# A change to a kernel

A Trainium2 kernel in Tile. Each change is traced through the code before it is run; then its result is given, and at the end why.

## The inputs

From the reference program:

~~~python
D_MODEL = 1024
BATCH = 1
SEQ = 512
DEPTH = 2
CHUNK = 64
EPS = 1e-6
GMLP_BLOCK = 128
A_HEADS = 4
A_WIDTH = D_MODEL // 2
A_HEAD_DIM = A_WIDTH // A_HEADS
POOL_WINDOWS = (2, 4, 8, 16)
B_GROUPS = len(POOL_WINDOWS)
B_WIDTH = D_MODEL // 2
B_GROUP_DIM = B_WIDTH // B_GROUPS
AB_IN_WIDTH = 2 * A_WIDTH + B_WIDTH
AB_OUT_WIDTH = A_WIDTH + B_WIDTH
RWKV_HEAD_DIM = 64
RWKV_HEADS = D_MODEL // RWKV_HEAD_DIM
DECAY_RANK = max(32, round(1.8 * D_MODEL ** 0.5 / 32) * 32)
AAA_RANK = max(32, round(1.8 * D_MODEL ** 0.5 / 32) * 32)
MV_RANK = max(32, round(1.3 * D_MODEL ** 0.5 / 32) * 32)
GATE_RANK = max(32, round(0.6 * D_MODEL ** 0.8 / 32) * 32)
GN_EPS = 64e-5
FFN_HIDDEN = ((8 * D_MODEL // 3 + 255) // 256) * 256
N_EVEN = (DEPTH + 1) // 2
N_ODD = DEPTH // 2
DEPTH_2 = 1
D_MIX = D_MODEL
D_NSA = D_MIX // 2
D_CONV = D_MIX - D_NSA
HEAD_DIM = 64
N_HEADS = D_NSA // HEAD_DIM
N_KV = 2
REP = N_HEADS // N_KV
KV_W = N_KV * HEAD_DIM
N_GATES = 3 * N_HEADS
def setup_inputs(seed=0):
    out = dict(first_inputs(seed))
    for name, value in second_inputs(seed + 1).items():
        if name != "x":
            out[name + "_2"] = value
    return out
def setup_inputs(seed=0):
    import zlib
    import numpy as np
    out = dict(_drawn_inputs(seed))
    spreads = {}
    factors = {'sgu_gain': 3.825,
     'rwkv_w1': 8.0,
     'rwkv_w2': 8.0,
     'rwkv_ln_b': 4.003,
     'pe_cmp_k_2': 4.028,
     'rwkv_a0': 2.742,
     'rwkv_a1': 3.071,
     'rwkv_a2': 3.057,
     'rwkv_k_k': 3.025,
     'rwkv_ln_w': 2.761}
    for name, (base, spread) in spreads.items():
        noise = np.random.default_rng([zlib.crc32(name.encode()), seed]).standard_normal(out[name].shape)
        drawn = base * np.exp(spread * noise) if base else spread * noise
        out[name] = jnp.asarray(drawn.astype(out[name].dtype))
    for name, factor in factors.items():
        out[name] = (out[name] * factor).astype(out[name].dtype)
    return out
~~~

## The kernel

This version passes the check below. Parts that the changes do not touch are left out, as marked.

~~~python
import numpy as np
from contextlib import ExitStack
import concourse.bass as bass
import concourse.tile as tile
from concourse import mybir
from concourse._compat import with_exitstack
F32 = mybir.dt.float32
F32R = mybir.dt.float32r
AF = mybir.ActivationFunctionType
OP = mybir.AluOpType
PSUM = bass.MemoryType.PSUM
T = 512
D = 1024
KT = 8
# ... lines 15 to 29 left out
C_MASK, C_BLK, C_SEL, C_RST, NCST = 128, 256, 384, 512, 1024
def _pack(inp):
# ... lines 32 to 50 left out
    a["ro"] = _blocks(g["rwkv_w_o"][0])
    a["rw1"] = _ktiles(g["rwkv_w1"][0])
# ... lines 53 to 64 stand in the diff
    a["nq"] = blk[0:4]
    a["nkc"], a["nvc"], a["nks"], a["nkw"] = blk[4], blk[5], blk[6], blk[8]
    vg = np.concatenate([w[:, 896:1024], w[:, 1152:1304]], 1)
# ... lines 68 to 87 left out
    vecs = [("mix0", g["mix_norm"][0]), ("mix1", g["mix_norm"][1]), ("ffn0", g["ffn_norm"][0]),
# ... lines 89 to 105 left out
    pc = np.ones((128, 64), np.float32)
    for gi in range(4):
        win = 2 ** (gi + 1)
        pc[:, 16 * gi:16 * gi + win] = win / np.minimum(np.arange(win) + 1, win)
# ... lines 110 to 116 stand in the diff
    s = np.arange(1024)[None, :]
    a["selT"] = np.ascontiguousarray(np.arange(16)[:, None] == s // 64).astype(np.float32)
    return a
class Kernel:
    def __init__(self, ctx, tc, aps, dbg=None):
# ... lines 122 to 124 left out
        self.const = P("const")
        self.ring = P("ring")
        self.main = P("main")
        self.tmp = P("tmp")
        self.ps = P("ps", space=PSUM)
        self.drampool = P("drampool", space=bass.MemoryType.DRAM)
        self.plan = []
        self.n_load = self.n_split = self.n_get = 0
        self.loaded, self.splits = {}, {}
    NRAW, NSPL = 4, 2
# ... lines 135 to 158 stand in the diff
        self._ahead()
        r = self.splits.pop(self.n_get)
        self.n_get += 1
        return r
    def mm3(self, ps, w, x, start, stop, swap=False):
        mm = self.nc.tensor.matmul
        (wh, wl), (xh, xl) = w, x
        mm(ps, wh, xh, start=start, stop=False)
        mm(ps, wh, xl, start=False, stop=False)
        mm(ps, wl, xh, start=False, stop=stop)
    def psum(self, name="mm", bufs=4):
        return self.ps.tile([128, 512], F32, name=name, tag=name, bufs=bufs)
    def t512(self, name, bufs=2, pool=None):
        return (pool or self.tmp).tile([128, 512], F32, name=name, tag=name, bufs=bufs)
    def vec(self, name, i, n=1):
        v, o = VOFF[name]
        return self.vecs[v][:, o + i:o + i + n]
    def xtile(self, slot):
        return self.main.tile([128, 2, 512], F32R, name=f"X{slot}", tag=f"X{slot}")
    def xparts(self, x):
        return x[:, 0, :], x[:, 1, :]
    def split_scaled(self, src, g, slot):
        nc = self.nc
        x = self.xtile(slot)
        nc.scalar.activation(x[:, 0, :], src, AF.Copy, scale=g)
        nc.vector.scalar_tensor_tensor(x[:, 1, :], src, g, x[:, 0, :].bitcast(F32), OP.mult, OP.subtract)
        return x
    def split(self, src, slot):
        nc = self.nc
        x = self.xtile(slot)
# ... lines 189 to 219 stand in the diff
        c = src.shape[1]
        v = self.tmp.tile([128, 8], F32, name="v_" + name, tag="nv")
        r = self.tmp.tile([128, 8], F32, name="r_" + name, tag="nr", bufs=2)
        s = self.tmp.tile([128, 8], F32, name="s_" + name, tag="ns")
# ... lines 224 to 227 left out
        return r
    def stat_cols(self, i=0):
# ... lines 230 to 275 stand in the diff
        nc, a = self.nc, self.a
# ... lines 277 to 293 stand in the diff
            for k in range(KT):
                X.append(self.split_scaled(self.H[:, k, :], self.vec("mix0", k), k))
                self.stat_add(self.H[:, k, :])
            U = pool.tile([128, 4, 512], F32, name="U")
# ... lines 298 to 310 stand in the diff
                for i in range(2):
                    k = 2 * p + i
                    c = slice(i * 512, (i + 1) * 512)
# ... lines 314 to 323 stand in the diff
                nc.vector.scalar_tensor_tensor(V[:, j, :], V[:, j, :], vr[:, j:j + 1], sg, OP.mult, OP.mult)
            def ev_p(gi, ps):
                z = self.t512("z", 2, pool)
                nc.vector.tensor_tensor(z, ps, st["rb"], OP.mult)
# ... lines 328 to 333 left out
                nc.vector.tensor_tensor(cur[:, 0:s], cur[:, 0:s], pcnt[:, 16 * gi:16 * gi + s], OP.mult)
                pd = self.t512("pd", 2, pool)
                nc.vector.scalar_tensor_tensor(pd, cur, 1.0 / s, z, OP.mult, OP.subtract)
                po = self.psum("aux", 4)
# ... lines 338 to 362 stand in the diff
            self.add(a[f"fg{l}"][b])
            self.add(a[f"fu{l}"][b])
# ... lines 365 to 367 left out
    def ffn(self, l):
        nc = self.nc
        X = [self.split_scaled(self.H[:, k, :], self.vec(f"ffn{l}", k), k) for k in range(KT)]
        with self.tc.tile_pool(name=f"ffn{l}", bufs=1) as pool:
            Z = [pool.tile([128, 2, 512], F32R, name=f"Z{i}") for i in range(FT)]
            st = {}
            def ev(b, ps):
# ... lines 375 to 378 left out
                    nc.vector.tensor_tensor(t, ps, st["rb"], OP.mult)
# ... lines 380 to 389 left out
            def ev_d(b, ps):
                h = self.H[:, b, :]
                t = self.t512("t0", 3)
                nc.vector.tensor_tensor(t, ps, st["rb"], OP.mult)
                nc.vector.tensor_tensor(h, h, t, OP.add)
                self.stat_add(h)
                if l:
                    self.stat_add(h, self.vec("final", b), 1)
            self.linear(Z, FT, ev_d, 8)
            if l:
# ... lines 400 to 411 stand in the diff
        self.add(a["rg2"][0])
        self.add(a["rg2"][1])
        for b in range(8):
            self.add(a["ro"][b])
    def pump(self, n):
# ... lines 417 to 422 stand in the diff
        KAP = float(np.exp(-0.5))
        es = ExitStack()
# ... lines 425 to 436 stand in the diff
            nc.vector.scalar_tensor_tensor(hn[:, k, 1:513], self.H[:, k, :], self.vec("mix1", k), rb, OP.mult, OP.mult)
        Hs = dram.tile([128, KT, T], F32, name="Hs")
        nc.gpsimd.dma_start(Hs, self.H)
        def mix(i):
            X = []
            for k in range(KT):
                x = self.t512("t0", 3)
                m = self.vec("mu", 8 * i + k)
                nc.scalar.activation(x, hn[:, k, 1:513], AF.Copy, scale=omu[:, 8 * i + k:8 * i + k + 1])
                nc.vector.scalar_tensor_tensor(x, hn[:, k, 0:512], m, x, OP.mult, OP.add)
                xt = self.xtile(k)
                nc.scalar.copy(xt[:, 0, :], x)
                nc.gpsimd.tensor_tensor(xt[:, 1, :], x, xt[:, 0, :].bitcast(F32), OP.subtract)
                X.append(xt)
            return X
        AR = pool.tile([128, 8, 2, 8, 64], F32, name="AR")
        BK = pool.tile([128, 8, 8, 2, 64], F32, name="BK")
# ... lines 454 to 492 stand in the diff
        nc.scalar.copy(inv[:, 0, :], cr)
        nc.vector.tensor_tensor(inv[:, 1, :], cr, inv[:, 0, :].bitcast(F32), OP.subtract)
        MT = self.main.tile([128, 64, 64], F32, name="MT", tag="H")
# ... lines 496 to 515 stand in the diff
        def mab(b):
            ps = self.psum("aux", 4)
# ... lines 518 to 525 left out
            for e in range(2):
                q = 64 * e
                nc.scalar.copy(MT[q:q + 32, 8 * b:8 * b + 8, :], pv[q:q + 32])
                q += 32
                nc.scalar.copy(MT[q:q + 32, 8 * b:8 * b + 8, 0:32], pv[q:q + 32, :, 0:32])
# ... lines 531 to 545 stand in the diff
        Dm = pool.tile([128, 2, 32, 32], F32, name="Dm", tag="pt", bufs=2)
        Tm = pool.tile([128, 2, 32, 32], F32, name="Tm", tag="pt", bufs=2)
        from collections import deque
        self.bg = deque()
        do = self.bg.append
        for j in range(2):
            do(lambda j=j: nc.vector.transpose(Dm[:, j], MT[:, 32 * j:32 * j + 32, 0:32].rearrange("p l t -> p t l")))
        nc.gpsimd.memset(Tm, 0.0)
# ... lines 554 to 560 stand in the diff
            nc.vector.tensor_tensor(Tm[:, :, s + 1:, 0:s + 1], Tm[:, :, s + 1:, 0:s + 1], o, OP.add)
# ... lines 562 to 602 left out
        st = {}
# ... lines 604 to 616 left out
        def pre_t(c):
            st["BK", c] = X4(4 + c % 2, [128, 8, 128], "BKt")
            st["UV", c] = X4(6 + c % 2, [128, 16, 64], "UV")
            for g in range(2):
# ... lines 621 to 634 stand in the diff
            return st["M", c][h % 2][:, h // 2, :]
        heads = [(h, h // 2, h % 2, slice(64 * (h % 2), 64 * (h % 2) + 64)) for h in range(16)]
        def z2step(c):
            st["Z2"] = ps = self.psum("aux", 4)
# ... lines 639 to 672 left out
        def ystep(c):
# ... lines 674 to 676 left out
            for h, b, e, r in heads:
                mm(pv[r, b, :], st["UV", c][:, h, :], M(c, h)[:, 64:128], start=True, stop=c == 0)
# ... lines 679 to 745 stand in the diff
        def ev_o(b, ps):
            h = self.H[:, b, :]
# ... lines 748 to 751 left out
        self.const2 = self.ctx.enter_context(tc.tile_pool(name="const2", bufs=1))
        self.vecs["vec2"] = self.const2.tile(list(a["vec2"].shape), F32, name="vecs2")
# ... lines 754 to 760 left out
    def bridge(self):
        nc = self.nc
        small = lambda n: self.const2.tile([128, 8], F32, name=n)
        gg = small("gg")
        nc.vector.tensor_tensor(gg, self.vec("final", 0, 8), self.vec("npre", 0, 8), OP.mult)
        self.X = [self.split_scaled(self.H[:, k, :], gg[:, k:k + 1], k) for k in range(KT)]
# ... lines 767 to 775 left out
        self.rc = rc = small("rc")
        nc.vector.tensor_tensor(rc[:, 0:4], r1[:, 0:4], r2[:, 0:4], OP.mult)
        self.rb = self.spread(rc)
# ... lines 779 to 813 left out
    def nsa(self):
        nc, a, tc = self.nc, self.a, self.tc
        mm = nc.tensor.matmul
        X, rb, rc = self.X, self.rb, self.rc
# ... lines 818 to 826 left out
        for i in range(8):
            nc.gpsimd.dma_start(TB[16 * i:16 * i + 16],
                                bass.AP(tensor=self.wdram.tensor, offset=self.wdram.offset + 127 - 16 * i,
                                        ap=[[8191, 16], [1024, 8], [1, 512]]))
        XC = {}
        for w in range(2):
# ... lines 833 to 839 stand in the diff
                xf = pool.tile([128, 16, 2, 32], F32, name="xf", tag="P", bufs=2)
# ... lines 841 to 859 left out
        KS = pool.tile([128, 2, 2, 2, 512], F32R, name="KS")
        for br in range(2):
            def ev_k(ps, br=br):
                t = self.t512("t0", 3)
                nc.vector.tensor_tensor(t, ps, rb, OP.mult)
                for gi in range(2):
                    r, o = slice(64 * gi, 64 * gi + 64), slice(64 - 64 * gi, 128 - 64 * gi)
                    hi, lo = KS[:, br, gi, 0, :], KS[:, br, gi, 1, :]
# ... lines 868 to 872 left out
        VP = pool.tile([128, 2, 4, 2, 320], F32R, name="VP")
# ... lines 874 to 877 left out
        for n in (3, 3, 2):
            hi, lo = self.get()
            for i in range(n):
                c = slice(280 * i, 280 * i + 280)
                for j in range(4):
                    tk = slice(j * 128, (j + 1) * 128)
                    self.mm3(pv[j][:, 0:280], (X[k][:, 0, tk], X[k][:, 1, tk]), (hi[:, c], lo[:, c]), k == 0, k == 7)
                k += 1
        for j in range(4):
# ... lines 887 to 890 left out
            hi, lo = (VP[:, i, j, :, 64:320].rearrange("p b (g d) -> p b g d", g=2)[:, :, :, 0:64] for i in range(2))
            nc.scalar.copy(hi, t4)
            nc.vector.tensor_tensor(lo, t4, hi.bitcast(F32), OP.subtract)
        HT = []
        for w in range(2):
            ps = self.psum("aux", 4)
            for p in range(4):
                hi, lo = self.get()
                for i in range(4):
                    ki = 4 * p + i
                    c, x = slice(256 * i, 256 * i + 256), slice(64 * ki, 64 * ki + 64)
                    self.mm3(ps[:64, 0:256], (XC[w][:, 0, x], XC[w][:, 1, x]), (hi[:, c], lo[:, c]), ki == 0, ki == 15)
            h = self.t512("t0", 3)
            nc.scalar.activation(h[:64, 0:256], ps[:64, 0:256], AF.Gelu_apprx_tanh)
# ... lines 905 to 911 stand in the diff
        ps = self.psum("aux", 4)
        for i in range(2):
            mm(ps[:, 0:64], k2[:, i, :], HT[0][:, i, :], start=i == 0, stop=i == 1)
# ... lines 915 to 918 left out
        ps = self.psum("aux", 4)
        for gi in range(2):
# ... lines 921 to 924 left out
        for gi in range(2):
            for r in range(4):
                pp, e = divmod(r, 2)
                q, d = slice(32 * r, 32 * r + 32), slice(64 * e, 64 * e + 64)
                src = ps[q, 64 * gi:64 * gi + 64]
# ... lines 930 to 936 stand in the diff
        def ev_cv(b, ps):
            i, j = divmod(b, 3)
            t = self.t512("t0", 3)
            nc.vector.tensor_tensor(t, ps, rb, OP.mult)
            p = cx[i % 2]
            if j == 0:
                st["c"] = t
# ... lines 944 to 950 stand in the diff
        CB = pool.tile([128, 8, 4, 32], F32, name="CB", tag="P", bufs=2)
# ... lines 952 to 958 left out
        for hf in range(2):
            ps = self.psum("aux", 4)
            pv = ps.rearrange("p (q h n) -> p q h n", q=2, h=8)
            for i in range(2):
                qt = 2 * hf + i
                for h in range(8):
                    gi = h // 4
# ... lines 966 to 972 left out
        nc.scalar.activation(zc, zc, AF.Exp, scale=-1.0)
# ... lines 974 to 980 left out
        for gi in range(2):
# ... lines 982 to 989 left out
        O = pool.tile([128, 4, 512], F32, name="O", tag="XC1")
        off = [0, 128, 384, 768]
        def s_part(u):
            h, br = divmod(u, 2)
            gi = h // 4
# ... lines 995 to 1027 left out
        def v_part(u, Ts):
            h, br = divmod(u, 2)
            pr, e = divmod(h, 2)
            gi = h // 4
# ... lines 1032 to 1048 left out
        Y = [self.split(O[:, i, :], i) for i in range(4)] + [self.split(CO[:, i, :], 4 + i) for i in range(4)]
# ... lines 1050 to 1052 left out
        def ev_o(b, ps):
            nc.scalar.copy(yb[:, b, :], ps)
            self.stat_add(ps)
        self.linear(Y, KT, ev_o, 8)
        rbp = self.stat_end()[1]
        self.stat_start()
# ... lines 1059 to 1065 stand in the diff
        nc = self.nc
        nc.scalar.activation(y, p[:, 2:514], AF.Copy, scale=self.vec(w, 2 * n + i))
        nc.vector.scalar_tensor_tensor(y, p[:, 1:513], self.vec(w, n + i), y, OP.mult, OP.add)
# ... lines 1069 to 1077 left out
    def ffn2(self):
        nc = self.nc
        X = [self.split_scaled(self.H[:, k, :], self.vec("fpre", k), k) for k in range(KT)]
        with self.tc.tile_pool(name="ffn2", bufs=1) as pool:
# ... lines 1082 to 1085 left out
            st = {}
            def ev(b, ps):
# ... lines 1088 to 1090 left out
                nc.vector.tensor_tensor(p[:, 2:514], ps, st["rb"], OP.mult)
# ... lines 1092 to 1104 left out
            def ev_d(b, ps):
# ... lines 1106 to 1108 left out
                ys.append(y)
            self.linear(Z, FT, ev_d, 8)
            rb = self.stat_end()[1]
# ... lines 1112 to 1118 stand in the diff
        self.plan_ffn(0)
        self.plan_rwkv()
        self.plan_ffn(1)
# ... lines 1122 to 1129 stand in the diff
        self.ffn(0)
        self.out("h0", self.H)
# ... lines 1132 to 1162 left out
~~~

## The check

Each version is built for the chip and then run in the instruction-level simulator with its race detector on. The run must end, and the outputs must be finite and agree with the reference within bounds. A version can fail by a data race, a semaphore race, a deadlock, NaN or inf, wrong values, a read of memory that it has not written, or a refusal by the build. The simulator fills memory that was never written with NaN and refuses most reads of bytes that still belong to an earlier tile. Tile gives a tile its slot at its first write; tiles of one tag take their slots in the order in which the code first writes them, while other ready work may be reordered; a deadlock over slots is found when the kernel is built.

## Change 1, to the kernel above

~~~diff
--- before.py
+++ after.py
@@ -53,12 +53,12 @@
     a["ra1"] = _ktiles(g["rwkv_a1"][0])
     a["rg1a"] = _ktiles(g["rwkv_g1"][0][:, :128])
     a["rg1b"] = _ktiles(g["rwkv_g1"][0][:, 128:])
-    a["rw2"] = np.ascontiguousarray(g["rwkv_w2"][0])
-    a["ra2"] = np.ascontiguousarray(g["rwkv_a2"][0])
+    a["rw2"] = np.tile(g["rwkv_w2"][0], (2, 1))
+    a["ra2"] = np.tile(g["rwkv_a2"][0], (2, 1))
     g2 = np.zeros((2, 128, 2, 512), np.float32)
     for i in range(2):
         g2[i, :, 0] = g["rwkv_g2"][0][:128, 512 * i:512 * i + 512]
-        g2[i, :32, 1] = g["rwkv_g2"][0][128:, 512 * i:512 * i + 512]
+        g2[i, 64:96, 1] = g["rwkv_g2"][0][128:, 512 * i:512 * i + 512]
     a["rg2"] = g2.reshape(2, 128, 1024)
     w = g["w_in_2"][0]
     blk = _blocks(w[:, :1280])
@@ -110,7 +110,7 @@
     a["pcnt"] = pc
     p, f = np.arange(128)[:, None], np.arange(128)[None, :]
     c[:, C_MASK:C_MASK + 128] = np.where(f < 64, p % 64 < f, p % 64 <= f - 64)
-    c[:, C_BLK:C_BLK + 128] = (p // 64 == f // 64) / 64.0
+    c[:, C_BLK:C_BLK + 128] = (p == f) - (p // 64 == f // 64) / 64.0
     c[:, C_SEL:C_SEL + 128] = f % 16 == 2 * (f // 16) + p // 64
     c[:, C_RST:C_RST + 512] = np.arange(512)[None, :] % 64 > 0
     a["cst"] = c
@@ -135,24 +135,31 @@
     def out(self, name, ap):
         if name in self.dbg:
             self.nc.gpsimd.dma_start(self.dbg[name], ap)
-    def add(self, ap):
-        self.plan.append(ap)
+    def add(self, ap, prep=None):
+        self.plan.append((ap, prep))
+    def _load(self):
+        ap = self.plan[self.n_load][0]
+        p, f = ap.shape
+        raw = self.ring.tile([128, 1024], F32, name="raw", tag="raw", bufs=self.NRAW)
+        self.nc.sync.dma_start(raw[:p, :f], ap)
+        self.loaded[self.n_load] = raw[:p, :f]
+        self.n_load += 1
     def _ahead(self):
         nc = self.nc
         while self.n_split < min(self.n_get + self.NSPL, len(self.plan)):
-            while self.n_load < min(self.n_split + self.NRAW, len(self.plan)):
-                ap = self.plan[self.n_load]
-                p, f = ap.shape
-                raw = self.ring.tile([128, 1024], F32, name="raw", tag="raw", bufs=self.NRAW)
-                nc.sync.dma_start(raw[:p, :f], ap)
-                self.loaded[self.n_load] = raw
-                self.n_load += 1
-            p, f = self.plan[self.n_split].shape
+            near = self.plan[self.n_split:self.n_split + self.NRAW + 1]
+            ahead = self.NRAW - any(prep is not None for _, prep in near)
+            while self.n_load < min(self.n_split + ahead, len(self.plan)):
+                self._load()
+            prep = self.plan[self.n_split][1]
             raw = self.loaded.pop(self.n_split)
+            if prep:
+                raw = prep(raw)
+            p, f = raw.shape
             hi = self.ring.tile([128, 1024], F32R, name="whi", tag="whi", bufs=self.NSPL)
             lo = self.ring.tile([128, 1024], F32R, name="wlo", tag="wlo", bufs=self.NSPL)
-            nc.scalar.copy(hi[:p, :f], raw[:p, :f])
-            nc.vector.tensor_tensor(lo[:p, :f], raw[:p, :f], hi[:p, :f].bitcast(F32), OP.subtract)
+            nc.scalar.copy(hi[:p, :f], raw)
+            nc.vector.tensor_tensor(lo[:p, :f], raw, hi[:p, :f].bitcast(F32), OP.subtract)
             self.splits[self.n_split] = (hi, lo)
             self.n_split += 1
     def get(self):
@@ -189,31 +196,37 @@
         nc.scalar.copy(x[:, 0, :], src)
         nc.vector.tensor_tensor(x[:, 1, :], src, x[:, 0, :].bitcast(F32), OP.subtract)
         return x
-    def linear(self, xs, kts, evac, nblk, width=128):
+    def linear(self, xs, kts, evac, nblk, width=128, order=None):
         for b in range(nblk):
             ps = self.psum()
             done = 0
             while done < kts:
                 hi, lo = self.get()
-                for i in range(min(8, kts - done)):
+                for n in range(min(8, kts - done)):
+                    i = order[n] if order else n
                     k = done + i
                     c = slice(i * width, (i + 1) * width)
-                    self.mm3(ps[:width, :], (hi[:, c], lo[:, c]), self.xparts(xs[k]), k == 0, k == kts - 1)
+                    self.mm3(ps[:width, :], (hi[:, c], lo[:, c]), self.xparts(xs[k]), done + n == 0,
+                             done + n == kts - 1)
                 done += min(8, kts - done)
             evac(b, ps)
     def stat_start(self, n=1):
         self.acc = [self.tmp.tile([128, 512], F32, name="acc", tag="acc", bufs=1) if i == 0 else
                     self.t512("acc2", 1, self.phase) for i in range(n)]
         self.acc_n = [0] * n
+        self.last = [None] * n
     def stat_add(self, src, g=1.0, i=0):
         nc = self.nc
         acc = self.acc[i]
         if self.acc_n[i] == 0:
             nc.scalar.activation(acc, src, AF.Square, scale=g)
         else:
-            sq = self.t512("sq")
+            sq = self.t512("sq", 3)
             nc.scalar.activation(sq, src, AF.Square, scale=g)
-            nc.gpsimd.tensor_tensor(acc, acc, sq, OP.add)
+            if self.acc_n[i] < KT - 1:
+                nc.gpsimd.tensor_tensor(acc, acc, sq, OP.add)
+            else:
+                self.last[i] = sq
         self.acc_n[i] += 1
     def rsqrt_cols(self, src, n, eps, name):
         nc = self.nc
@@ -230,46 +243,53 @@
         nc = self.nc
         ps = self.psum("aux", 4)
         for j in range(4):
-            nc.tensor.matmul(ps[:, j:j + 1], self.acc[i][:, j * 128:(j + 1) * 128], self.ones[:, 0:1],
-                             start=True, stop=True)
+            for x in (self.acc[i], self.last[i]):
+                nc.tensor.matmul(ps[:, j:j + 1], x[:, j * 128:(j + 1) * 128], self.ones[:, 0:1],
+                                 start=x is self.acc[i], stop=x is not self.acc[i])
         return ps[:, 0:4]
-    def spread(self, rc, bufs=1):
+    def spread(self, rc, bufs=1, shift=False):
         nc = self.nc
-        dg = self.t512("sq").rearrange("p (a b) -> p a b", a=4)
+        dg = self.t512("sq", 3).rearrange("p (a b) -> p a b", a=4)
         nc.vector.tensor_tensor(dg, self.ident[:, None, :].to_broadcast([128, 4, 128]),
                                 rc[:, 0:4, None].to_broadcast([128, 4, 128]), OP.mult)
         ps = self.psum("aux", 4)
         nc.tensor.matmul(ps, self.ones, dg.rearrange("p a b -> p (a b)"), start=True, stop=True)
-        rb = self.tmp.tile([128, 512], F32, name="rb", tag="rb", bufs=bufs)
-        nc.scalar.copy(rb, ps)
-        return rb
-    def stat_end(self):
+        rb = self.tmp.tile([128, 514], F32, name="rb", tag="rb", bufs=bufs)
+        if shift:
+            nc.gpsimd.memset(rb[:, 0:1], 0.0)
+        nc.scalar.copy(rb[:, 1:513], ps)
+        return rb if shift else rb[:, 1:513]
+    def stat_end(self, shift=False):
         rc = self.rsqrt_cols(self.stat_cols(), D, EPS, "n")
-        return rc, self.spread(rc)
+        return rc, self.spread(rc, shift=shift)
     def consts(self):
         nc, a = self.nc, self.a
         self.H = self.main.tile([128, KT, T], F32, name="H")
+        self.vecs = {"vec": self.const.tile(list(a["vec"].shape), F32, name="vecs")}
+        nc.gpsimd.dma_start(self.vecs["vec"], a["vec"])
         for k in range(KT):
             nc.sync.dma_start(self.H[:, k, :], a["xT"][k])
-        self.vecs = {"vec": self.const.tile(list(a["vec"].shape), F32, name="vecs")}
-        nc.scalar.dma_start(self.vecs["vec"], a["vec"])
+            if k < 1:
+                self._load()
         cst = self.const.tile(list(a["cst"].shape), F32, name="cst")
-        nc.scalar.dma_start(cst, a["cst"])
+        nc.gpsimd.dma_start(cst, a["cst"])
         self.ident = cst[:, 0:128]
         self.mask = cst[:, C_MASK:C_MASK + 128]
-        self.blk = cst[:, C_BLK:C_BLK + 128]
+        self.cen = cst[:, C_BLK:C_BLK + 128]
         self.sel = cst[:, C_SEL:C_SEL + 128].rearrange("p (b h) -> p b h", b=8)
         self.rst = cst[:, C_RST:C_RST + 512]
         self.ones = self.const.tile([128, 128], F32, name="ones")
         nc.vector.memset(self.ones, 1.0)
+        self.omu = self.const.tile([128, 48], F32, name="omu")
+        nc.vector.tensor_scalar(self.omu, self.vec("mu", 0, 48), -1.0, 1.0, OP.mult, OP.add)
     def plan_mixer0(self):
         a = self.a
-        for b in range(4):
-            self.add(a["win_u"][b])
         for p in range(4):
             self.add(a["win_v"][:, p * 1024:(p + 1) * 1024])
         for b in range(4):
             self.add(a["win_p"][b])
+        for b in range(4):
+            self.add(a["win_u"][b])
         for b in range(8):
             self.add(a["wout"][b])
     def mixer0(self):
@@ -277,17 +297,17 @@
         with ExitStack() as es:
             pool = es.enter_context(self.tc.tile_pool(name="m0", bufs=1))
             sw = pool.tile([128, 4, 128], F32, name="sw")
-            nc.scalar.dma_start(sw, a["sguw"])
+            nc.gpsimd.dma_start(sw, a["sguw"])
             pw = pool.tile([128, 4, 128], F32, name="pw")
-            nc.scalar.dma_start(pw, a["poolw"])
+            nc.gpsimd.dma_start(pw, a["poolw"])
             sb = pool.tile([128, 4, 128], F32, name="sb")
-            nc.scalar.dma_start(sb, bass.AP(tensor=a["sgub"].tensor, offset=a["sgub"].offset,
+            nc.gpsimd.dma_start(sb, bass.AP(tensor=a["sgub"].tensor, offset=a["sgub"].offset,
                                             ap=[[0, 128], [128, 4], [1, 128]]))
             sg = pool.tile([128, 512], F32, name="sg")
-            nc.scalar.dma_start(sg, bass.AP(tensor=a["sgug"].tensor, offset=a["sgug"].offset,
+            nc.gpsimd.dma_start(sg, bass.AP(tensor=a["sgug"].tensor, offset=a["sgug"].offset,
                                             ap=[[0, 128], [1, 512]]))
             pcnt = pool.tile([128, 64], F32, name="pcnt")
-            nc.scalar.dma_start(pcnt, a["pcnt"])
+            nc.gpsimd.dma_start(pcnt, a["pcnt"])
             nc.gpsimd.memset(sw[64:128, :, 0:64], 0.0)
             X = []
             self.stat_start()
@@ -298,13 +318,6 @@
             V = pool.tile([128, 4, 512], F32, name="V")
             YB = pool.tile([128, 4, 512], F32, name="YB")
             st = {}
-            def ev_u(b, ps):
-                if b == 0:
-                    st["rc"], st["rb"] = self.stat_end()
-                t = self.t512("t0", 3)
-                nc.vector.tensor_tensor(t, ps, st["rb"], OP.mult)
-                nc.scalar.activation(U[:, b, :], t, AF.Gelu)
-            self.linear(X, KT, ev_u, 4)
             pv = [self.psum() for _ in range(4)]
             for p in range(4):
                 hi, lo = self.get()
@@ -314,10 +327,11 @@
                     for j in range(4):
                         tk = slice(j * 128, (j + 1) * 128)
                         self.mm3(pv[j], (X[k][:, 0, tk], X[k][:, 1, tk]), (hi[:, c], lo[:, c]), k == 0, k == KT - 1)
+            st["rc"], st["rb"] = self.stat_end()
             vs = pool.tile([128, 4], F32, name="vs")
             for j in range(4):
                 nc.scalar.activation(V[:, j, :], pv[j], AF.Gelu, scale=st["rc"][:, j:j + 1])
-                sq = self.t512("sq")
+                sq = self.t512("sq", 3)
                 nc.scalar.activation(sq, V[:, j, :], AF.Square, accum_out=vs[:, j:j + 1])
             vr = self.rsqrt_cols(vs, 512, EPS, "v")
             for j in range(4):
@@ -338,25 +352,28 @@
                 nc.tensor.matmul(po, pw[:, gi, :], pd, start=True, stop=True)
                 nc.scalar.activation(YB[:, gi, :], po, AF.Copy, scale=self.vec("pools", gi))
             self.linear(X, KT, ev_p, 4)
-            Y = []
-            for h in range(4):
-                ps = self.psum("aux", 4)
+            def ev_u(h, ps):
+                t = self.t512("t0", 3)
+                nc.vector.tensor_tensor(t, ps, st["rb"], OP.mult)
+                nc.scalar.activation(U[:, h, :], t, AF.Gelu)
+                pm = self.psum("aux", 4)
                 for n in range(4):
-                    nc.tensor.matmul(ps[:, n * 128:(n + 1) * 128], V[:, n, h * 128:(h + 1) * 128], sw[:, h, :],
+                    nc.tensor.matmul(pm[:, n * 128:(n + 1) * 128], V[:, n, h * 128:(h + 1) * 128], sw[:, h, :],
                                      start=True, stop=True)
                 t = self.t512("t0", 3)
-                nc.vector.tensor_tensor(t.rearrange("p (a b) -> p a b", a=4), ps.rearrange("p (a b) -> p a b", a=4),
+                nc.vector.tensor_tensor(t.rearrange("p (a b) -> p a b", a=4), pm.rearrange("p (a b) -> p a b", a=4),
                                         sb[:, h:h + 1, :].to_broadcast([128, 4, 128]), OP.add)
-                nc.vector.tensor_tensor(t, t, U[:, h, :], OP.mult)
-                Y.append(self.split(t, h))
-            for gi in range(4):
-                Y.append(self.split(YB[:, gi, :], 4 + gi))
+                nc.vector.tensor_tensor(U[:, h, :], t, U[:, h, :], OP.mult)
+            self.linear(X, KT, ev_u, 4)
+            Y = {}
+            for k in (4, 5, 6, 7, 0, 1, 2, 3):
+                Y[k] = self.split(YB[:, k - 4, :] if k > 3 else U[:, k, :], k)
             self.stat_start()
             def ev_o(b, ps):
                 h = self.H[:, b, :]
                 nc.vector.tensor_tensor(h, h, ps, OP.add)
                 self.stat_add(h)
-            self.linear(Y, KT, ev_o, 8)
+            self.linear(Y, KT, ev_o, 8, order=(4, 5, 6, 7, 0, 1, 2, 3))
     def plan_ffn(self, l):
         a = self.a
         for b in range(FT):
@@ -400,12 +417,13 @@
                 self.bridge()
     def plan_rwkv(self):
         a = self.a
-        self.add(a["rw1"])
+        self.add(a["rw1"], lambda r: self.prep_mu(r, 1, 64, (0, 1)))
+        self.add(a["ra1"], lambda r: self.prep_mu(r, 4, 64, (0, 1)))
         self.add(a["rw2"])
-        self.add(a["ra1"])
         self.add(a["ra2"])
-        self.add(a["rg1a"])
-        self.add(a["rg1b"])
+        self.add(a["rg1a"], lambda r: self.prep_mu(r, 5, 128, (0,)))
+        self.add(a["rg1a"], lambda r: self.prep_mu(r, 5, 128, (1,)))
+        self.add(a["rg1b"], lambda r: self.prep_mu(r, 5, 32, (0, 1)))
         for n in ("rk", "rr", "rv"):
             for b in range(8):
                 self.add(a[n][b])
@@ -417,6 +435,14 @@
         for _ in range(n):
             if self.bg:
                 self.bg.popleft()()
+    def prep_mu(self, raw, i, n, which):
+        t = self.ring.tile([128, 1024], F32, name="wmu", tag="raw", bufs=self.NRAW)
+        t = t[:, :8 * n * len(which)].rearrange("p (k s n) -> p k s n", k=8, n=n)
+        for j, w in enumerate(which):
+            m = (self.omu if w == 0 else self.vec("mu", 0, 48))[:, 8 * i:8 * i + 8]
+            self.nc.vector.tensor_tensor(t[:, :, j, :], raw.rearrange("p (k n) -> p k n", k=8),
+                                         m[:, :, None].to_broadcast([128, 8, n]), OP.mult)
+        return t.rearrange("p k s n -> p (k s n)")
     def rwkv(self):
         nc, a, tc = self.nc, self.a, self.tc
         mm = nc.tensor.matmul
@@ -425,12 +451,19 @@
         pool = es.enter_context(tc.tile_pool(name="rw", bufs=1))
         dram = es.enter_context(tc.tile_pool(name="rwd", bufs=1, space=bass.MemoryType.DRAM))
         selT = pool.tile([128, 2048], F32, name="selT", tag="pt", bufs=2)
-        nc.scalar.dma_start(selT[:16, 0:1024], a["selT"])
-        selTr = pool.tile([16, 8, 128], F32R, name="selTr")
-        nc.scalar.copy(selTr.rearrange("p b f -> p (b f)"), selT[:16, 0:1024])
-        omu = pool.tile([128, 48], F32, name="omu")
-        nc.vector.tensor_scalar(omu, self.vec("mu", 0, 48), -1.0, 1.0, OP.mult, OP.add)
-        rb = self.stat_end()[1]
+        selTr = pool.tile([48, 8, 128], F32R, name="selTr")
+        for q in (0, 32):
+            nc.scalar.dma_start(selT[q:q + 16, 0:1024], a["selT"])
+            nc.scalar.copy(selTr[q:q + 16].rearrange("p b f -> p (b f)"), selT[q:q + 16, 0:1024])
+        small = pool.tile([128, 2, 512], F32R, name="small")
+        omu = self.omu
+        nka = pool.tile([128, 8], F32, name="nka")
+        nc.vector.tensor_scalar(nka, self.vec("k_a", 0, 8), -1.0, None, OP.mult)
+        selr = pool.tile([128, 8, 16], F32R, name="selr")
+        nc.scalar.copy(selr, self.sel)
+        X = [self.split_scaled(self.H[:, k, :], self.vec("mix1", k), k) for k in range(KT)]
+        rbs = self.stat_end(shift=True)[1]
+        rb = rbs[:, 1:513]
         hn = pool.tile([128, KT, 514], F32, name="hn", tag="hn")
         nc.gpsimd.memset(hn[:, :, 0:1], 0.0)
         for k in range(KT):
@@ -454,39 +487,66 @@
         PC = pool.tile([128, 8, 8], F32, name="PC")
         A, R, B, K = AR[:, :, 0], AR[:, :, 1], BK[:, :, :, 0, :], BK[:, :, :, 1, :]
         c64 = lambda t: t.rearrange("p (c t) -> p c t", c=8)
-        low = pool.tile([64, 2, 512], F32R, name="low", tag="low")
-        def lowrank(i, func, dst, bias):
-            X = mix(i)
-            lo_t = self.t512("t0", 3)
+        def lowrank(func):
+            res = []
             def ev(b, ps):
-                nc.scalar.activation(lo_t[:64, :], ps[:64, :], func)
-                nc.scalar.copy(low[:, 0, :], lo_t[:64, :])
-                nc.vector.tensor_tensor(low[:, 1, :], lo_t[:64, :], low[:, 0, :].bitcast(F32), OP.subtract)
-            self.linear(X, KT, ev, 1, 64)
+                u, w = self.t512("t0", 3), self.t512("t0", 3)
+                nc.vector.tensor_tensor(u[:64], ps[:64], rb[:64], OP.mult)
+                nc.gpsimd.memset(w[:64, 0:1], 0.0)
+                nc.vector.tensor_tensor(w[:64, 1:512], ps[64:128, 0:511], rb[64:128, 0:511], OP.mult)
+                nc.vector.tensor_tensor(u[:64], u[:64], w[:64], OP.add)
+                if func is not None:
+                    nc.scalar.activation(u[:64], u[:64], func)
+                low = pool.tile([128, 2048], F32R, name="low", tag="pt", bufs=2)[:, 0:512]
+                nc.scalar.copy(low[:64], u[:64])
+                nc.vector.tensor_tensor(low[64:128], u[:64], low[:64].bitcast(F32), OP.subtract)
+                res.append(low)
+            self.linear(X, KT, ev, 1)
+            return res[0]
+        def second(low, dst, bias):
             wh, wl = self.get()
             for b in range(8):
                 ps = self.psum()
                 c = slice(b * 128, (b + 1) * 128)
-                self.mm3(ps, (wh[:64, c], wl[:64, c]), self.xparts(low), True, True)
+                mm(ps, wh[:, c], low, start=True, stop=False)
+                mm(ps, wl[:, c], low, start=False, stop=True)
                 nc.scalar.activation(dst[:, b], c64(ps), AF.Sigmoid, bias=self.vec(bias, b))
-        lowrank(1, AF.Tanh, A, "w0")
-        lowrank(4, AF.Copy, B, "a0")
-        X = mix(5)
-        GA = pool.tile([128, 512], F32, name="GA")
-        GB = pool.tile([32, 512], F32, name="GB")
-        self.linear(X, KT, lambda b, ps: nc.scalar.activation(GA, ps, AF.Sigmoid), 1)
-        self.linear(X, KT, lambda b, ps: nc.scalar.activation(GB, ps[:32, :], AF.Sigmoid), 1, 32)
+        lw, la = lowrank(AF.Tanh), lowrank(None)
+        second(lw, A, "w0")
+        second(la, B, "a0")
+        GA = self.tmp.tile([128, 512], F32, name="GA", tag="acc", bufs=1)
+        GB = self.t512("t0", 3)[64:96]
+        gp = []
+        self.linear(X, KT, lambda b, ps: gp.append(ps), 2)
+        self.linear(X, KT, lambda b, ps: gp.append(ps), 1, 64)
+        for dst, p, q, n in ((GA, gp[0], gp[1], 128), (GB, gp[2][:32], gp[2][32:64], 32)):
+            w = self.t512("t0", 3)
+            w = w if n == 128 else w[64:96]
+            rq = rb if n == 128 else rb[32:64]
+            nc.vector.tensor_tensor(dst, p, rb[:n], OP.mult)
+            nc.gpsimd.memset(w[:, 0:1], 0.0)
+            nc.vector.tensor_tensor(w[:, 1:512], q[:, 0:511], rq[:, 0:511], OP.mult)
+            nc.vector.tensor_tensor(dst, dst, w, OP.add)
+            nc.scalar.activation(dst, dst, AF.Sigmoid)
+        nc.scalar.copy(small[64:96, 0, :], GB)
+        nc.vector.tensor_tensor(small[64:96, 1, :], GB, small[64:96, 0, :].bitcast(F32), OP.subtract)
         X = mix(2)
         pn = self.psum("aux", 4)
+        def head_sums(ps, q, b):
+            x = pool.tile([128, 2, 512], F32R, name="hs", tag="pt", bufs=2)
+            nc.scalar.copy(x[:, 0, :], q)
+            nc.gpsimd.tensor_tensor(x[:, 1, :], q, x[:, 0, :].bitcast(F32), OP.subtract)
+            for i in range(2):
+                mm(ps[:16, :], selr[:, b, :], x[:, i, :], start=b == 0 and i == 0, stop=b == 7 and i == 1)
         def ev_k(b, ps):
             nc.scalar.copy(K[:, b], c64(ps))
-            sq = self.t512("sq")
+            sq = self.t512("sq", 3)
             nc.scalar.activation(sq, ps, AF.Square, scale=self.vec("k_k", b))
-            mm(pn[:16, :], self.sel[:, b, :], sq, start=b == 0, stop=b == 7)
+            head_sums(pn, sq, b)
         self.linear(X, KT, ev_k, 8)
         X = mix(0)
-        inv = pool.tile([64, 2, 512], F32R, name="inv", tag="low")[:16]
-        cx, cs, cr = (self.t512(n, m)[:16, :] for n, m in (("sq", 2), ("t0", 3), ("t0", 3)))
+        inv = small[0:16]
+        cx, cs, cr = (self.t512(n, m)[:16, :] for n, m in (("sq", 3), ("t0", 3), ("t0", 3)))
         nc.vector.tensor_scalar(cx, pn[:16, :], 1e-24, None, OP.max)
         nc.scalar.activation(cs, cx, AF.Sqrt)
         self.newton(cr, cx, cs)
@@ -496,20 +556,21 @@
         def prep(b):
             pt = pool.tile([128, 4, 512], F32, name="pt", tag="pt", bufs=2)
             kk, cum, pinv, t = pt[:, 0, :], pt[:, 1, :], pt[:, 2, :], pt[:, 3, :]
+            t2 = cum
             ps = self.psum("aux", 4)
-            mm(ps, selTr[:, b, :], inv[:, 0, :], start=True, stop=False)
-            mm(ps, selTr[:, b, :], inv[:, 1, :], start=False, stop=True)
+            mm(ps, selTr[0:16, b, :], inv[:, 0, :], start=True, stop=False)
+            mm(ps, selTr[0:16, b, :], inv[:, 1, :], start=False, stop=True)
             nc.vector.scalar_tensor_tensor(c64(kk), K[:, b], self.vec("k_k", b), c64(ps), OP.mult, OP.mult)
             nc.vector.tensor_tensor_scan(cum, self.rst, AR[:, b, 0].rearrange("p c t -> p (c t)"), 0.0,
                                          OP.mult, OP.add)
             nc.scalar.activation(R[:, b], c64(cum), AF.Exp, scale=-KAP)
             nc.scalar.activation(pinv, cum, AF.Exp, scale=KAP)
             nc.gpsimd.tensor_copy(PC[:, b, :], R[:, b, :, 63])
-            nc.vector.tensor_scalar(t, B[:, b], 1.0, self.vec("k_a", b), OP.subtract, OP.mult)
-            nc.vector.scalar_tensor_tensor(t, t, 1.0, K[:, b], OP.add, OP.mult)
-            nc.vector.tensor_tensor(K[:, b], c64(t), c64(pinv), OP.mult)
-            nc.vector.tensor_tensor(c64(t), B[:, b], c64(kk), OP.mult)
-            nc.vector.tensor_tensor(B[:, b], c64(t), c64(pinv), OP.mult)
+            nc.scalar.activation(c64(t), B[:, b], AF.Identity, scale=self.vec("k_a", b), bias=nka[:, b:b + 1])
+            nc.vector.scalar_tensor_tensor(c64(t), c64(t), 1.0, K[:, b], OP.add, OP.mult)
+            nc.gpsimd.tensor_tensor(c64(t2), B[:, b], c64(kk), OP.mult)
+            nc.vector.tensor_tensor(B[:, b], c64(t2), c64(pinv), OP.mult)
+            nc.gpsimd.tensor_tensor(K[:, b], c64(t), c64(pinv), OP.mult)
             nc.vector.scalar_tensor_tensor(A[:, b, :, 1:64], c64(kk)[:, :, 1:64], -1.0, R[:, b, :, 0:63],
                                            OP.mult, OP.mult)
             nc.gpsimd.tensor_scalar(A[:, b, :, 0:1], c64(kk)[:, :, 0:1], -1.0, None, OP.mult)
@@ -531,15 +592,15 @@
         pb = self.psum("aux", 4)
         def ev_r(b, ps):
             nc.vector.tensor_tensor(R[:, b], c64(ps), R[:, b], OP.mult)
-            q = self.t512("sq")
+            q = self.t512("sq", 3)
             nc.vector.scalar_tensor_tensor(c64(q), R[:, b], self.vec("r_k", b), K[:, b], OP.mult, OP.mult)
-            mm(pb[:16, :], self.sel[:, b, :], q, start=b == 0, stop=b == 7)
+            head_sums(pb, q, b)
             mab(b)
             if b < 7:
                 prep(b + 1)
         prep(0)
         self.linear(X, KT, ev_r, 8)
-        bon = pool.tile([64, 2, 512], F32R, name="bon", tag="low")[:16]
+        bon = small[0:16]
         nc.scalar.copy(bon[:, 0, :], pb[:16, :])
         nc.vector.tensor_tensor(bon[:, 1, :], pb[:16, :], bon[:, 0, :].bitcast(F32), OP.subtract)
         X = mix(3)
@@ -554,7 +615,7 @@
         nc.gpsimd.memset(Tm.rearrange("p j t s -> p j (t s)")[:, :, 0::33], 1.0)
         def sub(s):
             n = 31 - s
-            o = self.t512("sq")[:, :2 * n * (s + 1)].rearrange("p (j t r) -> p j t r", j=2, t=n)
+            o = self.t512("sq", 3)[:, :2 * n * (s + 1)].rearrange("p (j t r) -> p j t r", j=2, t=n)
             sh = [128, 2, n, s + 1]
             nc.vector.tensor_tensor(o, Dm[:, :, s + 1:, s:s + 1].to_broadcast(sh),
                                     Tm[:, :, s:s + 1, 0:s + 1].to_broadcast(sh), OP.mult)
@@ -621,14 +682,14 @@
                 ps = self.psum()
                 for i in range(4):
                     b = 4 * g + i
-                    mm(ps[:, i * 128:(i + 1) * 128], BK[:, b, c].rearrange("p s t -> p (s t)"), self.ident,
-                       start=True, stop=True)
+                    nc.tensor.transpose(ps[:, i * 128:(i + 1) * 128], BK[:, b, c].rearrange("p s t -> p (s t)"),
+                                        self.ident)
                 nc.scalar.copy(st["BK", c][:, 4 * g:4 * g + 4, :], ps.rearrange("p (a b) -> p a b", a=4))
             for g in range(2):
                 ps = self.psum()
                 for i in range(4):
                     b = 4 * g + i
-                    mm(ps[64:128, i * 128:(i + 1) * 128], v[:, b, c * 64:c * 64 + 64], self.ident,
+                    mm(ps[64:128, i * 128:(i + 1) * 128], v[:, b, c * 64:c * 64 + 64], self.cen,
                        start=True, stop=True)
                 nc.scalar.copy(st["UV", c][64:128, 8 * g:8 * g + 8, :], ps[64:128].rearrange("p (a b) -> p a b", a=8))
         def M(c, h):
@@ -679,67 +740,64 @@
                 if c:
                     mm(pv[r, b, :], S[r, b, :], AR[r, b, 1, c, :], start=False, stop=True)
             nc.scalar.copy(R[:, :, c, :], pv)
-        def gn1(c):
-            ps = self.psum("aux", 4)
-            mm(ps, self.blk, R[:, :, c, :], start=True, stop=True)
-            st["yc"] = yc = self.t512("t0", 3)
-            nc.vector.tensor_tensor(yc.rearrange("p (b t) -> p b t", b=8), R[:, :, c, :],
-                                    ps.rearrange("p (b t) -> p b t", b=8), OP.subtract)
-            st["sq"] = sq = self.t512("sq")
-            nc.scalar.activation(sq, yc, AF.Square)
-        def gn2(c):
-            ps = self.psum("aux", 4)
-            mm(ps, self.blk, st["sq"], start=True, stop=True)
-            x, s, r = self.t512("sq"), self.t512("t0", 3), self.t512("t0", 3)
-            nc.vector.tensor_scalar(x, ps, 64e-5, None, OP.add)
+            st["sq"] = sq = self.t512("sq", 3)
+            nc.scalar.activation(sq, ps, AF.Square)
+        pvar = self.psum("aux", 4)
+        rst = small[32:48]
+        def gn(c):
+            tk = slice(64 * c, 64 * c + 64)
+            for b in range(8):
+                mm(pvar[32:48, tk], self.sel[:, b, :], st["sq"][:, 64 * b:64 * b + 64], start=b == 0, stop=b == 7)
+            q = self.t512("t0", 3)[32:48].rearrange("p (a t) -> p a t", a=8)
+            x, s, r = q[:, 0], q[:, 1], q[:, 2]
+            nc.vector.tensor_scalar(x, pvar[32:48, tk], 1.0 / 64, 64e-5, OP.mult, OP.add)
             nc.scalar.activation(s, x, AF.Sqrt)
             self.newton(r, x, s)
-            nc.vector.tensor_tensor(R[:, :, c, :], st["yc"].rearrange("p (b t) -> p b t", b=8),
-                                    r.rearrange("p (b t) -> p b t", b=8), OP.mult)
+            nc.scalar.copy(rst[:, 0, tk], r)
+            nc.vector.tensor_tensor(rst[:, 1, tk], r, rst[:, 0, tk].bitcast(F32), OP.subtract)
         pre_m(0)
         pre_t(0)
         z2step(0)
         for c in range(8):
             zstep(c)
-            if c:
-                gn1(c - 1)
             if c < 7:
                 pre_m(c + 1)
             ustep(c)
             if c:
-                gn2(c - 1)
+                gn(c - 1)
             if c < 7:
                 pre_t(c + 1)
                 z2step(c + 1)
             sstep(c) if c < 7 else None
             ystep(c)
-        gn1(7)
-        gn2(7)
+        gn(7)
         self.out("wy", AR)
         self.H = self.main.tile([128, KT, T], F32, name="H", tag="H")
         nc.gpsimd.dma_start(self.H, Hs)
-        G = pool.tile([128, 4, 512], F32R, name="G", tag="pt", bufs=2)
+        G = pool.tile([128, 2, 512], F32R, name="G", tag="pt", bufs=2)
         nc.scalar.copy(G[:, 0, :], GA)
         nc.vector.tensor_tensor(G[:, 1, :], GA, G[:, 0, :].bitcast(F32), OP.subtract)
-        nc.scalar.copy(G[:32, 2, :], GB)
-        nc.vector.tensor_tensor(G[:32, 3, :], GB, G[:32, 2, :].bitcast(F32), OP.subtract)
         X = []
         for b in range(8):
             if b % 4 == 0:
                 wh, wl = self.get()
             pbn = self.psum("aux", 4)
             for i in range(2):
-                mm(pbn, selTr[:, b, :], bon[:, i, :], start=i == 0, stop=i == 1)
+                mm(pbn, selTr[0:16, b, :], bon[:, i, :], start=i == 0, stop=i == 1)
             pg = self.psum("aux", 4)
             c = slice(b % 4 * 128, b % 4 * 128 + 128)
             d = slice(512 + b % 4 * 128, 640 + b % 4 * 128)
             self.mm3(pg, (wh[:, c], wl[:, c]), (G[:, 0, :], G[:, 1, :]), True, False)
-            self.mm3(pg, (wh[:32, d], wl[:32, d]), (G[:32, 2, :], G[:32, 3, :]), False, True)
+            self.mm3(pg, (wh[64:96, d], wl[64:96, d]), (small[64:96, 0, :], small[64:96, 1, :]), False, True)
+            bv = v[:, b, :]
+            nc.vector.tensor_tensor(bv, bv, pbn, OP.mult)
+            nc.scalar.activation(bv, bv, AF.Identity, bias=self.vec("ln_b", b))
+            pr = self.psum("aux", 4)
+            for i in range(2):
+                mm(pr, selTr[32:48, b, :], rst[:, i, :], start=i == 0, stop=i == 1)
             y = self.t512("t0", 3)
-            nc.scalar.activation(c64(y), R[:, b], AF.Identity, scale=self.vec("ln_w", b), bias=self.vec("ln_b", b))
-            bv = self.t512("sq")
-            nc.vector.tensor_tensor(bv, v[:, b, :], pbn, OP.mult)
-            nc.vector.tensor_tensor(y, y, bv, OP.add)
+            nc.vector.scalar_tensor_tensor(c64(y), R[:, b], self.vec("ln_w", b), c64(pr), OP.mult, OP.mult)
+            nc.gpsimd.tensor_tensor(y, y, bv, OP.add)
             nc.vector.tensor_tensor(y, y, pg, OP.mult)
             X.append(self.split(y, b))
         self.stat_start()
@@ -833,7 +891,7 @@
             def ev_c(ps, w=w):
                 t = self.t512("t0", 3)
                 nc.vector.tensor_tensor(t, ps, rb, OP.mult)
-                A2 = self.t512("sq").rearrange("p (g u) -> p g u", g=2)
+                A2 = self.t512("sq", 3).rearrange("p (g u) -> p g u", g=2)
                 for gi in range(2):
                     for par in range(2):
                         nc.scalar.copy(A2[64 * par:64 * par + 64, gi, :], t[64 * gi:64 * gi + 64, par::2])
@@ -905,7 +963,7 @@
             pt = self.psum("aux", 4)
             for i in range(2):
                 nc.tensor.transpose(pt[:, 64 * i:64 * i + 64], h[:64, 128 * i:128 * i + 128], self.ident[:64, :64])
-            ht = pool.tile([128, 2, 64], F32, name=f"HT{w}")
+            ht = pool.tile([128, 516], F32, name="ht", tag=f"cx{w}")[:, 0:128].rearrange("p (k n) -> p k n", k=2)
             nc.scalar.copy(ht, pt[:, 0:128].rearrange("p (k n) -> p k n", k=2))
             HT.append(ht)
         KC = pool.tile([128, 2, 64], F32R, name="KC")
@@ -930,7 +988,7 @@
                 nc.scalar.copy(VCP[q, 0, gi, pp, d], src)
                 nc.vector.tensor_tensor(VCP[q, 1, gi, pp, d], src, VCP[q, 0, gi, pp, d].bitcast(F32), OP.subtract)
         CO = pool.tile([128, 4, 512], F32, name="CO", tag="XC0")
-        cx = [pool.tile([128, 516], F32, name=f"cx{i}") for i in range(2)]
+        cx = [pool.tile([128, 516], F32, name="cx", tag=f"cx{i}") for i in range(2)]
         for i in range(2):
             nc.vector.memset(cx[i][:, 0:2], 0.0)
         st = {}
@@ -944,7 +1002,7 @@
             elif j == 1:
                 nc.vector.tensor_tensor(p[:, 2:514], st["c"], t, OP.mult)
             else:
-                y = self.t512("sq")
+                y = self.t512("sq", 3)
                 self.conv(y, p, "cmw", 4, i)
                 nc.vector.tensor_tensor(CO[:, i, :], y, t, OP.mult)
         self.linear(X, KT, ev_cv, 12)
@@ -1059,7 +1117,7 @@
         for k in range(KT):
             t = self.t512("t0", 3)
             nc.vector.scalar_tensor_tensor(t, yb[:, k, :], self.vec("npost", k), rbp, OP.mult, OP.mult)
-            nc.vector.tensor_tensor(self.H[:, k, :], self.H[:, k, :], t, OP.add)
+            nc.gpsimd.tensor_tensor(self.H[:, k, :], self.H[:, k, :], t, OP.add)
             self.stat_add(self.H[:, k, :])
         es.close()
     def conv(self, y, p, w, n, i):
@@ -1112,7 +1170,7 @@
             for k in range(KT):
                 t = self.t512("t0", 3)
                 nc.vector.scalar_tensor_tensor(t, ys[k], self.vec("fpost", k), rb, OP.mult, OP.mult)
-                nc.vector.tensor_tensor(t, t, self.H[:, k, :], OP.add)
+                (nc.gpsimd if k % 2 else nc.vector).tensor_tensor(t, t, self.H[:, k, :], OP.add)
                 nc.sync.dma_start(self.a["out"][k], t)
     def build(self, upto=99):
         self.plan_mixer0()
@@ -1122,8 +1180,8 @@
         self.plan_nsa()
         self.plan_ffn2()
         self.consts()
+        self.mixer0()
         self.bias_scratch()
-        self.mixer0()
         self.out("h0m", self.H)
         if upto == 0:
             return
~~~

### Trace

1. Hunks in the diff's order.
- `_pack`: `rw2`, `ra2` stacked to 128 rows; gate tail moves to rows 64:96 of `g2`; `C_BLK` becomes identity minus block mean.
- Streaming: plan holds `(ap, prep)`; `_load`; the prep tile shares tag `raw` (4 slots).
- `linear` gains `order`; stats keep the eighth square in `last`; `sq` goes to 3 buffers; `rb` is 514 wide with `shift`.
- `consts`: queues, an early load, `omu`. mixer0: V, pool, U order; small DMAs move to gpsimd.
- rwkv: plan order, `prep_mu`, `selTr` on 48 partitions, `small`, `selr`, `nka`; low ranks on unmixed X; `low` and `hs` on tag `pt`; `GA` on `acc`, `GB` on `t0`.
- `prep(b)` re-engined; `transpose` and `cen` in `pre_t`; `gn` with `pvar` held over the chunk loop; new tail.
- nsa: `ht` on tags `cx0`, `cx1`. Some adds move to gpsimd; `bias_scratch` runs after mixer0.

2. Ring `raw`. Can `wmu` find all four slots held by loads that wait behind it? Let the first prep be split s. At s-5, `near` covers s-5..s-1, `ahead` is 4, so loads reach s-2. At s-4, `ahead` is 3 and loads also reach s-2. At s they reach s+2: three raws plus `wmu(s)` make four. Raw s+2 may reuse raw s-1 after its split or prep; `wmu(s)` may reuse `wmu(s-1)` after its two splits. After the last prep `ahead` is 4, and the last new load waits only for `wmu` to be split. No cycle. In `consts`, `_load` runs once with the plan already built; `n_load` 1 then continues to 4.

3. Plan against gets. mixer0 takes four V, four P, four U, eight `wout`, matching the plan. rwkv takes rw1, ra1 (the two `lowrank` calls), rw2, ra2, then rg1a twice (nblk 2), then rg1b. This matches. `linear(order=...)` starts at n=0 with k=4 and stops at n=7 with k=3; weight slice and `xs[k]` both use k.

4. `prep_mu` shapes. n=64 with two parts gives 8·2·64 = 1024; n=128 with one gives 1024; n=32 with two gives 512, width 64. In each k block the first n columns are (1-mu)W, the next mu·W. `omu` is written in `consts` from `vecs["vec"]`, and `mu` was read in rwkv before `vec2` existed, so it lies there.

5. Token shift. Wanted: rb[t]·ps_a[t] + rb[t-1]·ps_b[t-1]. `w[:64, 1:512]` takes `ps[64:128, 0:511]` times `rb[64:128, 0:511]`, with column 0 set to 0. `rb` is `rbs[:, 1:513]`, so index t is token t. X carries the gain `mix1` but not rb, so the product is the old mix. Each multiply has one PSUM and one SBUF input. The adds have both inputs at partition 0, or at 64 for `GB`. The Trainium skill's VectorE page warns of two SBUF inputs that start in different quadrants; `low[64:128]` reads `u[:64]` and `low[:64]`, both 0, and only the output differs.

6. `second`. Rank is 64, the tiled weight 128 rows. `low` holds high part above, remainder below; `wh` and `wl` over all 128 rows give all four products. Two `low` tiles occupy both `pt` slots once `selT` has been copied; `hs` waits for their matmuls, which precede it. In ev_r, `hs` alternates with `pt(b+1)`, and `pt(b)` is finished before, so two slots serve.

7. Gates. `gp` holds three of four `mm` banks and the loop needs no other. On `t0`, first writes are w1, `GB`, w2: three slots. `GA` takes `acc` after `stat_cols` read it; the next `stat_start` comes after `GA` is copied into `G`. `small[64:96]` meets `wh[64:96, d]`, where `g2` has the 32 rows. In `pg` the 128-row matmuls share row group 64 with the last ones, so no free row tile runs beside them into that bank.

8. Stats. Eight adds per set: the first fills `acc`, 2 to 7 accumulate, the eighth is `last`. Does the kept `sq` starve the ring? In `ffn(1)` two are kept; `spread` takes the third for `dg`. In mixer0 no `sq` is taken between the eighth and `stat_end`. `stat_cols` starts on `acc` and stops on `last` per column, in sequence.

9. Centering. Does centering v equal centering y? UV rows 64:128 become v minus its head mean over value columns. Every value column undergoes the same linear recurrence from zero state, so U, S and y are centered too. `cen` is symmetric, so its use as moving operand is right. The bonus reads uncentered `v`, overwritten only in the tail after `pre_t`. The transpose output equals the old identity product, in F32.

10. `gn(c)`. `st["sq"]` from `ystep(c)` is read in iteration c+1 before `ystep(c+1)` replaces it. `sq[:, 64b:64b+64]` against `sel[:, b]` sums each head to rows 32:48. At c=0, 1 and 7 the columns `tk` are 0:64, 64:128, 448:512. A later start clears bits, not data, by the skill's PSUM page; each group is finished by b=7 and read at once anyway. The factor 1/64 plus 64e-5 matches the old variance. x, s, r and `rst` all start at partition 32.

11. `pvar` takes one `aux` bank for the loop. The old `gn1` and `gn2` took short ones. Three remain for Z2 and the transient sums; `zstep`, `ustep` and `sstep` are left out, so their peak cannot be counted. The tail uses `pbn`, `pg`, `pr` after `gn(7)`.

12. Tail. `selTr[32:48]` is written by the loop over q in (0, 32) and meets `rst` at partition 32. `selTr[0:16]` meets `inv` and `bon`, successive contents of `small[0:16]`; `inv` is read by all `prep` calls before `bon` is written. y = R·ln_w·rstd + v·bonus + ln_b, then the gate: the old formula.

13. `prep(b)`. B·k_a - k_a, plus 1, times K is the old value. `t2` reuses `cum` after both exponentials read it. K is written after t has read it. All gpsimd operands are SBUF, including `hs`, `H`, `t`, `bv`. B, K and `pinv` are tracked as tile accesses.

14. mixer0 and nsa. `U` is gelu'd in `ev_u` before its product with the mixed V; `st["rb"]` exists before `ev_p`. The Y splits reuse X slots after the last `linear(X)`. `HT[0]` and `HT[1]` are consumed before the `cx` memsets. `bias_scratch` is left out; its `wdram` is read only in nsa.

15. rw loses `low` (4096), `GA` and `GB` (4096) and `omu` (192), and gains `small` (4096), `selr` (512), `nka` (32). tmp gains 2048 plus 32; const gains 192. The rwkv total falls; other phases grow about 2 KiB or less, and no full total can be formed.

16. Weighing: no printed line shows a fault. The riskiest new access is `pvar` with `rst` at partitions 32:48; it closes on `for q in (0, 32):` and on `gn` reading each column group right after its own stop. What remains is the unseen `aux` peak. The forecast is a pass.

Verdict before the run: it passes the check (chance of passing: 80 in 100).

### Result

The version passed the check.

## Why change 1 passed

A near version deadlocked:

~~~text
DeadlockException: Deadlock detected!
Tile wmu_3281 (needed by I-3282, InstTensorTensor from kernel.py::441) is waiting for a slot of tag 'raw' of pool 'ring' (bufs=4); all of that tag's slots are held by raw_3188, raw_3219, raw_3249, raw_3279.
If the tiles on a line above must be live at the same time, raise bufs= for their tag or give some of them another tag.
  line 1214, in kernel: with tile.TileContext(nc) as tc:
~~~

From that version to this one:

~~~diff
--- before.py
+++ after.py
@@ -148,5 +148,7 @@
         nc = self.nc
         while self.n_split < min(self.n_get + self.NSPL, len(self.plan)):
-            while self.n_load < min(self.n_split + self.NRAW, len(self.plan)):
+            near = self.plan[self.n_split:self.n_split + self.NRAW + 1]
+            ahead = self.NRAW - any(prep is not None for _, prep in near)
+            while self.n_load < min(self.n_split + ahead, len(self.plan)):
                 self._load()
             prep = self.plan[self.n_split][1]
~~~

The easiest place to break is tag `raw`, with `NRAW` = 4 slots. The change lets `prep_mu` draw `wmu` from that tag while the raw weights it reads still hold slots.

The near version ran the load loop to `self.n_split + self.NRAW`. At a split s with a prep, raws s to s+3 then hold four slots. Raw s is released only once `wmu` has been written from it, so `wmu` waits for ever. The message says so: `wmu_3281` waits for a slot of tag 'raw', all held by `raw_3188`, `raw_3219`, `raw_3249`, `raw_3279`.

The passing line is `ahead = self.NRAW - any(prep is not None for _, prep in near)`. At split s it stops loads at s+2, so three raws and one `wmu` make four. With two preps in a row, s+3 takes raw s's slot, and `wmu` of s+1 takes that of `wmu` s after its two splits. After the last prep e, loads go on to e+4, into the slots of raw e and of `wmu` e.

The deciding rule, that a tile waits for a free slot of its tag, comes from the message; the counts come from the code. A smaller `near` window was not run.

On a chip. No chip run of this version is shown, and a pass in the simulator leaves that open.

The trace in hindsight. No step that bears on the result is false. Step 4's sentence on each k block holds only where `which` is `(0, 1)`; the two `rg1a` entries hold one part each. Step 2 decided it: its counts (loads to s-2 at s-5 and s-4, to s+2 at s, three raws plus `wmu`) recount correctly, and the near version's deadlock is the case it asked about. Step 16 names `pvar` as the riskiest access instead; no run shows that one failing.

The pass settles, for the simulator, the `aux` peak of step 11 and the space of step 15. Step 11 said that left-out lines bear on its peak. Step 9's recurrence, step 14's last use of `HT[1]` and its claim on `wdram` also rest partly on left-out lines.

To carry over. When a prefetch ring also supplies a tile made from its own entries, count the raws loaded ahead plus the derived tile against the tag's `bufs`, at the first such entry, at two in a row and just after the last.
